# A change to a kernel

A Trainium2 kernel in raw Bass. Each change is traced through the code before it is run; then its result is given, and at the end why.

## The inputs

From the reference program:

~~~python
D_MODEL = 1024
BATCH = 1
SEQ = 256
DEPTH = 2
F32 = jnp.float32
CHUNK = 64
N_EVEN = (DEPTH + 1) // 2
N_ODD = DEPTH // 2
NORM_EPS = 1e-6
A_Q_HEADS = 8
A_KV_HEADS = 2
A_GROUP = A_Q_HEADS // A_KV_HEADS
A_HEAD_DIM = D_MODEL // 16
A_WINDOW = 128
A_WINDOW_CHUNKS = A_WINDOW // CHUNK
B_HEADS = 4
B_DK = D_MODEL // 8
B_DV = D_MODEL // 8
C_HEADS = 8
C_DK = D_MODEL // 16
C_DV = D_MODEL // 16
C_CONV = 4
D_HEADS = 4
D_DK = D_MODEL // 16
D_DV = D_MODEL // 8
ROPE_BASE = 10000.0
MOE_GROUPS = 4
MOE_EXPERTS_PER_GROUP = 8
MOE_TOP_K = 2
MOE_HIDDEN = D_MODEL // 8
EVEN_SPLITS = (A_Q_HEADS * A_HEAD_DIM, A_KV_HEADS * A_HEAD_DIM, A_KV_HEADS * A_HEAD_DIM,
               B_HEADS * B_DK, B_HEADS * B_DK, B_HEADS * B_DV, B_HEADS * B_DV)
EVEN_IN = sum(EVEN_SPLITS)
EVEN_MIX = A_Q_HEADS * A_HEAD_DIM + B_HEADS * B_DV
C_QKV = C_HEADS * (2 * C_DK + C_DV)
ODD_IN = sum(ODD_SPLITS)
ODD_MIX = C_HEADS * C_DV + D_HEADS * D_DV
~~~

The reference program's inputs, by name, type and shape:

~~~text
x: float32 [1, 256, 1024]
mix_norm: float32 [2, 1024]
moe_norm: float32 [2, 1024]
ev_w_in: float32 [1, 1024, 2816]
ev_w_out: float32 [1, 1024, 1024]
a_q_gain: float32 [1, 64]
a_k_gain: float32 [1, 64]
a_sinks: float32 [1, 8]
b_lb_logits: float32 [3, 512]
b_out_gain: float32 [1, 128]
od_w_in: float32 [1, 1024, 3600]
od_w_out: float32 [1, 1024, 1024]
c_conv_w: float32 [1, 4, 1536]
c_a_log: float32 [1, 8]
c_dt_bias: float32 [1, 8]
c_out_gain: float32 [1, 64]
d_out_gain: float32 [1, 4, 128]
d_out_bias: float32 [1, 4, 128]
moe_w_rg: float32 [2, 1024, 4]
moe_b_rg: float32 [2, 4]
moe_w_re: float32 [2, 1024, 32]
moe_b_re: float32 [2, 32]
moe_w_gate: float32 [2, 4, 8, 1024, 128]
moe_w_up: float32 [2, 4, 8, 1024, 128]
moe_w_down: float32 [2, 4, 8, 128, 1024]
~~~

## The kernel

This version passes the check below. Parts that the changes do not touch are left out, as marked.

~~~python
from contextlib import ExitStack
import numpy as np
import concourse.bass as bass
from concourse import mybir
F32 = mybir.dt.float32
F32R = mybir.dt.float32r
U8 = mybir.dt.uint8
ALU = mybir.AluOpType
ACT = mybir.ActivationFunctionType
AX = mybir.AxisListType.X
P = 128
T = 256
NT = T // P
D = 1024
KT = D // P
CH = 64
# ... lines 17 to 24 left out
C_ID, C_TRIU, C_SLOW, C_STRIU, C_ONES, C_NEG, C_IOTA = (i * P for i in range(7))
# ... lines 26 to 34 left out
LEVELS = (1, 2, 4, 8, 16, 32, 64)
# ... lines 36 to 42 left out
def constant_table():
    c = np.zeros((P, C_END), np.float32)
    s, t = np.arange(P)[:, None], np.arange(P)[None, :]
# ... lines 46 to 50 left out
    c[:, C_NEG:C_NEG + P] = np.where(s <= t, 0.0, NEG)
    c[:, C_IOTA:C_IOTA + P] = t
    tt = np.arange(T)[None, :]
    for h in range(4):
        log_gamma = np.log(1.0 - 2.0 ** (-5.0 - h))
        dec = np.where(tt >= s, np.exp(np.maximum(tt - s, 0) * log_gamma), 0.0) * 64.0 ** -0.5
        c[:, C_DEC + h * T:C_DEC + (h + 1) * T] = dec
    freq = (10000.0 ** (-np.arange(0, 64, 2, dtype=np.float32) / 64)).astype(np.float32)
    for i in range(NT):
        ang = (np.arange(P, dtype=np.float32)[:, None] + i * P) * freq[None, :]
        c[:, C_COS + 32 * i:C_COS + 32 * (i + 1)] = np.cos(ang)
        c[:, C_SIN + 32 * i:C_SIN + 32 * (i + 1)] = np.sin(ang)
    c[:, C_SEL] = np.arange(P) < 64
    c[:, C_SEL + 1] = np.arange(P) >= 64
    c[:, C_LOW8:C_LOW8 + 64] = (np.arange(8)[None, :] < np.arange(8)[:, None]).ravel()
    c[:, C_LOW4:C_LOW4 + 16] = (np.arange(4)[None, :] < np.arange(4)[:, None]).ravel()
    c[:, C_HEAD:C_HEAD + 512] = np.arange(512)[None, :] // 64 == np.arange(P)[:, None]
    c[:, C_BLK:C_BLK + 4] = np.arange(4)[None, :] == np.arange(P)[:, None] // CAP
# ... lines 69 to 76 stand in the diff
ODD_CHUNKS = [("feat", 0, 384), ("feat", 384, 384), ("feat", 768, 384), ("feat", 1152, 384),
              ("tok", 1920, 384), ("tok", 2304, 384), ("tok", 2688, 384), ("tok", 3072, 384),
              ("tok", 1536, 384), ("tok", 3456, 144)]
# ... lines 80 to 85 left out
def program(nc, x, mix_norm, moe_norm, ev_w_in, ev_w_out, a_q_gain, a_k_gain, a_sinks, b_lb_logits,
# ... lines 87 to 90 left out
    with ctx:
        base = (nc.sbuf_base + 31) // 32 * 32
        top = [base]
        def at(name, shape, off, dt=F32):
            return nc.alloc_sbuf_tensor_at(name, shape, dt, offset=off)
# ... lines 96 to 109 left out
        CT = sb("CT", [P, C_END])
        MK = sb("MK", [P, len(LEVELS), P], U8)
        MKC = sb("MKC", [P, 6, CH], U8)
# ... lines 113 to 119 left out
        gb = top[0]
        top[0] += D * 4
        DGR = at("DGR", [P, NT, P], gb)
# ... lines 123 to 127 left out
        ident = CT[:, C_ID:C_ID + P]
        def mask(level):
            return MK[:, level, :]
# ... lines 131 to 140 left out
        ht = m.at
        HTH = m.take("HTH", [P, KT, T], F32R)
        HTL = m.take("HTL", [P, KT, T], F32R)
# ... lines 144 to 150 stand in the diff
        TB = m.take("TB", [P, NT, 1024])
        TQ = m.take("TQ", [P, 4, T])
# ... lines 153 to 158 left out
        ML = m.take("ML", [P, 2, 4 * T])
        PTS = at("PTS", [P, NT, 8, P], mix + (2 * 768 + 2 * 1024 + 4 * T) * 4)
# ... lines 161 to 165 left out
        SQA = at("SQA", [P, NT, 640], hh)
        KD = at("KD", [P, NT, 2, 2, 64], hh + NT * 640 * 4)
        SB = at("SB", [P, NT, 8, P], hh)
        SQB = at("SQB", [P, NT, 4, P], gb)
        VS = ROWS[:, :]
        m = Map(mix, END)
        TM = m.take("TM", [P, NT, 2064])
        cb = m.at
        CB = m.take("CB", [P, 12, T + 4])
# ... lines 175 to 177 left out
        U = m.take("U", [P, NT, 8, 64])
        R1 = m.take("R1", [P, 8, 64])
# ... lines 180 to 191 stand in the diff
        QTD = at("QTD", [P, 4, T], ub)
        m = Map(ov, ov + 2 * UNITS * UNIT * 4)
        QRD = m.take("QRD", [P, NT, 8, 64])
        TMP = m.take("TMP", [P, NT, 8, 64])
        SQD = m.take("SQD", [P, NT, 512])
        ATD = m.take("ATD", [P, 4, 384])
        SPW = at("SPW", [P, 3 * D], gb)
        m = Map(ht + 8192, hh)
        PTR = m.take("PTR", [P, QUADS, T], F32R)
        HL = at("HL", [P, NT, D], hh, F32R)
        m = Map(mix, END)
# ... lines 203 to 217 left out
        PS = ctx.enter_context(nc.psum_tensor("PS", [P, 8, 512], F32))
        sems = {}
        cnt = {}
        def sem(name):
            if name not in sems:
                sems[name] = ctx.enter_context(nc.semaphore(name))
            return sems[name]
        def done(ins, name, n=1):
            ins.then_inc(sem(name), n)
            cnt[name] = cnt.get(name, 0) + n
            return cnt[name]
        def linker(eng, name):
            def link(ins, also=None):
                if also is not None:
                    eng.wait_ge(sem(also), done(ins, also))
                else:
                    eng.wait_ge(sem(name), done(ins, name))
# ... lines 235 to 282 left out
        D_PIECES = [(0, 2, 6), (1, 3, 7)]
        C_PIECES = [(2, 0, 0), (3, 1, 1)]
        def residual_ready(eng, n, tile=1):
# ... lines 286 to 288 left out
            else:
                eng.wait_ge(sem("proj_ev"), outs_before[layer, "out", 2] + 1 + tile)
# ... lines 291 to 309 left out
        def _(sp):
# ... lines 311 to 329 left out
            def chunks_in(l, what):
                w = (w_in if what == "in" else w_out)[l]
                for c, (_, c0, n) in enumerate(CHUNKS[l] if what == "in" else OUT_CHUNKS):
# ... lines 333 to 341 left out
                    src = w[0, :, c0:c0 + n].rearrange("(k p) n -> p k n", p=P)
                    if i == 0:
                        sp.dma_start(raw[:, 0:2], src[:, 0:2]).then_inc(sem("first"), 16)
                        raw, src = raw[:, 2:], src[:, 2:]
                    sp.dma_start(raw, src).then_inc(sem(f"landed{s}"), 16)
            def experts_in(l):
                def load(kind, q, j, m):
                    g, e = divmod(4 * q + j, E)
                    if m < 2:
                        src = (moe_w_gate, moe_w_up)[m][l, g, e].rearrange("(p k) f -> p (k f)", p=P)
                        sp.dma_start(gate_up_raw(q, j)[:, m * D:(m + 1) * D], src).then_inc(sem(f"{kind}{q % 2}"), 16)
# ... lines 353 to 450 left out
            for i in range(NT):
                for b in range(2):
# ... lines 453 to 456 left out
                    cs = slice(512 * b, 512 * b + 512)
                    sp.dma_start(ov_[:, i, cs], X[:, i, cs]).then_inc(sem("out"), 16)
# ... lines 459 to 491 left out
        def project(pe, layer, what, c):
            kind, _, w = (CHUNKS[layer] if what == "in" else OUT_CHUNKS)[c]
            n_out = NT if kind == "tok" else w // P
            if bank_free(layer, what, c, n_out):
                pe.wait_ge(sem("proj_ev"), bank_free(layer, what, c, n_out))
# ... lines 497 to 500 left out
        def project_unit(pe, layer, what, c, j):
# ... lines 502 to 510 left out
                for kk in range(2):
                    k = 2 * j + kk
                    for n in range(n_out):
# ... lines 514 to 518 left out
                        else:
                            cs = slice(n * P, (n + 1) * P)
# ... lines 521 to 551 left out
        def rsqrt(pool, link, name, out, ss, tmp, scale, n=1, rows=slice(0, P)):
# ... lines 553 to 558 left out
        proj_total = {0: outs_before[0, "out", 0], 1: outs_before[1, "out", 0]}
        N_PAR = 17
        @block.gpsimd
        def _(pool):
# ... lines 563 to 566 left out
            def param(dst, src):
                pool.dma_start(dst, src).then_inc(sem("par_in"), 16)
# ... lines 569 to 580 left out
            pool.dma_start(MKF[:, :, :], masks).then_inc(sem("mk_in"), 16)
# ... lines 582 to 594 left out
            n_par += param(RB[:, :, 0:G], moe_b_rg.rearrange("(o l) n -> o l n", o=1).to_broadcast([P, 2, G]))
            n_par += param(RB[:, :, G:], moe_b_re.rearrange("(o l) n -> o l n", o=1).to_broadcast([P, 2, G * E]))
            for l in range(2):
                pool.dma_start(RW[:, l, :, 0:G], moe_w_rg[l].rearrange("(k p) n -> p k n", p=P)).then_inc(sem("rw_in"), 16)
# ... lines 599 to 608 stand in the diff
            pool.wait_ge(sem("pt"), 2)
            for l in range(2):
# ... lines 611 to 614 left out
            for L in range(2, 9):
                if L == 6:
                    pool.wait_ge(sem("sumsq"), 1)
                    rsqrt(pool, link, "root", ARS, ASS, ASS, 1.0 / 64)
# ... lines 619 to 621 left out
                if L <= 6:
# ... lines 623 to 626 left out
                    ref = v[:, :, h - 1:h].to_broadcast([P, n, h])
                    done(nc.gpsimd.tensor_tensor(out=dv[:, :, h:], in0=v[:, :, h:], in1=ref, op=ALU.subtract), "b_d")
                    done(nc.gpsimd.tensor_tensor(out=dv[:, :, 0:h], in0=ref, in1=v[:, :, 0:h], op=ALU.subtract), "b_d")
                elif L == 7:
                    v, dv = (a.rearrange("p (n c) -> p n c", c=P) for a in (bf, d))
                    done(nc.gpsimd.tensor_copy(dv[:, :, CH:], v[:, :, CH:]), "b_d")
                    done(nc.gpsimd.tensor_tensor(out=dv[:, :, 0:CH], in0=v[:, :, CH - 1:CH].to_broadcast([P, 8, CH]),
                                                 in1=v[:, :, 0:CH], op=ALU.subtract), "b_d")
                else:
                    v, dv = LB[:, :, :], d.rearrange("p (h t) -> p h t", h=4)
                    sh = [P, 4, CH]
                    bl = BL01.unsqueeze(2)
                    link(nc.gpsimd.tensor_tensor(out=bl, in0=v[:, :, 63:64], in1=v[:, :, 127:128], op=ALU.add))
                    nc.gpsimd.tensor_copy(dv[:, :, 128:192], v[:, :, 128:192])
                    nc.gpsimd.tensor_tensor(out=dv[:, :, 192:256], in0=v[:, :, 192:256],
                                            in1=v[:, :, 191:192].to_broadcast(sh), op=ALU.add)
                    done(nc.gpsimd.tensor_tensor(out=dv[:, :, 64:128], in0=v[:, :, 127:128].to_broadcast(sh),
                                                 in1=v[:, :, 64:128], op=ALU.subtract), "b_d")
                    done(nc.gpsimd.tensor_tensor(out=dv[:, :, 0:64], in0=bl.to_broadcast(sh),
                                                 in1=v[:, :, 0:64], op=ALU.subtract), "b_d")
            for i in range(NT):
                pool.wait_ge(sem("sumsq"), 2 + i)
                b4 = slice(4 * i, 4 * i + 4)
                rsqrt(pool, link, "root", BRS[:, b4], BSS[:, b4], BSS[:, b4], 1.0 / 128)
# ... lines 651 to 659 left out
            pool.dma_start(DG[:, :], d_out_gain.rearrange("o h n -> o (h n)")[0].partition_broadcast(P)).then_inc(sem("dg_in"), 16)
            pool.dma_start(DB[:, :], d_out_bias.rearrange("o h n -> o (h n)")[0].partition_broadcast(P)).then_inc(sem("dg_in"), 16)
# ... lines 662 to 668 stand in the diff
            xr = TM[:, :, 528:1040].rearrange("p i (h n) -> p i h n", n=64)
            x1, x2 = xr[:, :, :, 0:32], xr[:, :, :, 32:64]
            cos, sin = (CT[:, c:c + 64].rearrange("p (i n) -> p i n", i=2).unsqueeze(2).to_broadcast([P, 2, 8, 32])
# ... lines 672 to 681 left out
            pool.wait_ge(sem("sumsq"), 4)
            link(nc.gpsimd.tensor_tensor(out=CRK, in0=CSS, in1=NH[:, 0:32], op=ALU.pow))
# ... lines 684 to 696 stand in the diff
                done(nc.gpsimd.tensor_tensor(out=COS_[:, c4], in0=COS_[:, c4], in1=NH[:, 0:4], op=ALU.pow), "root")
            if stop == 3:
# ... lines 699 to 701 left out
        def _(act):
            link = linker(act, "act_step")
            def norm(n):
                for i in range(NT):
                    if n == 0:
                        act.wait_ge(sem(f"x_in{i}"), 16)
                        done(nc.scalar.activation(H[:, i, :], X[:, i, :], ACT.Square, scale=1.0 / 32,
                                                  accum_out=MSQ[:, 2 * i:2 * i + 1]), "ms")
                        continue
                    for b in range(2):
                        act.wait_ge(sem("comb_x"), 4 * PARTS - 3 + 2 * i + b)
                        cs = slice(512 * b, 512 * b + 512)
                        done(nc.scalar.activation(H[:, i, cs], X[:, i, cs], ACT.Square, scale=1.0 / 32,
                                                  accum_out=MSQ[:, 2 * i + b:2 * i + b + 1]), "ms")
            def norm_hi(layer, kb):
                for k in (2 * kb, 2 * kb + 1):
                    act.wait_ge(sem("hT_ps"), 12 * layer + k + 1)
                    done(nc.scalar.activation(HTH[:, k, :], PS[:, NORM_BANK[k], 0:T], ACT.Copy,
                                              scale=GC[:, KT * layer + k:KT * layer + k + 1]), "hT_hi")
            def lhs_hi(n, pieces):
                for at, kb, bank in pieces:
                    act.wait_ge(sem("hT_ps"), 12 * (n // 2) + 8 + at + 1)
                    done(nc.scalar.activation(HTH[:, 2 * kb:2 * kb + 2, :], PS[:, bank, :].rearrange("p (k t) -> p k t", k=2),
                                              ACT.Copy), "hT_hi")
# ... lines 726 to 762 left out
            def out_split(layer, n):
                c, j = OUT_UNITS[layer][n]
                split_hi(act, slot_of[layer, "out", c], j)
            def router_input(l):
# ... lines 767 to 771 left out
                def squares(c):
                    _, c0, w = OUT_CHUNKS[c]
                    for i in range(NT):
                        act.wait_ge(sem("proj_ev"), outs_before[l, "out", c] + i + 1)
# ... lines 776 to 791 left out
            def moe(l):
# ... lines 793 to 795 left out
                def gathered(g):
                    w = T if g < G else SPILL
                    for u in range(5):
                        t = 5 * ((G + 1) * l + NTH[g]) + u
                        act.wait_ge(sem("g_ps"), t + 1)
                        src = PS[:, 6 + t % 2, :]
# ... lines 802 to 858 left out
            act.wait_ge(sem("pt"), done(nc.scalar.activation(GC, PS[:, 7, 0:2 * KT], ACT.Copy), "pt"))
# ... lines 860 to 871 left out
            def log_forget():
                act.wait_ge(sem("proj_ev"), outs_before[0, "in", 3])
# ... lines 874 to 880 left out
            def qk_squares():
                act.wait_ge(sem("proj_ev"), outs_before[0, "in", 5])
# ... lines 883 to 891 left out
            def swapped_values():
                act.wait_ge(sem("proj_ev"), outs_before[0, "in", 5])
# ... lines 894 to 903 left out
            def probs_T(i):
                act.wait_ge(sem("a_PT"), 2 * i + 2)
                b = (4, 2)[i]
                done(nc.scalar.activation(PTS[:, i, :, :], PS[:, b:b + 2, :].rearrange("p a (h t) -> p (a h) t", t=P), ACT.Copy),
                     "a_PTS")
            def own_state():
                act.wait_ge(sem("b_cp"), 7)
                act.wait_ge(sem("b_mm"), 8)
                done(nc.scalar.activation(AT[0:64, :, :, CH:].rearrange("p i h t -> p (i h) t"),
                                          PS[0:64, 7, :].rearrange("p (n t) -> p n t", n=8), ACT.Copy), "b_off")
            def first_state():
                act.wait_ge(sem("b_mm"), 9)
                done(nc.scalar.activation(AXB[:, :, :], PS[:, 6, :].rearrange("p (h t) -> p h t", h=4), ACT.Copy), "b_off")
            def squares(i):
                act.wait_ge(sem("b_O"), i + 1)
                done(nc.scalar.activation(SQB[:, i, :, :], PS[:, 7 - i, :].rearrange("p (h n) -> p h n", h=4), ACT.Square), "b_sq")
            def output_gate():
                act.wait_ge(sem("proj_ev"), proj_total[0])
# ... lines 922 to 926 left out
            evacuate(0, 2)
            split(3, 3)
# ... lines 929 to 935 stand in the diff
            split(5, 2, 3)
            b_exp(3)
# ... lines 938 to 985 left out
            def layer1_early(c):
                if 2 <= c < 6:
                    conv_tanh(c - 2)
                if c == 6:
# ... lines 990 to 994 left out
                    done(nc.scalar.activation(SQC[:, :, :], SL[:, 0:8, :], ACT.Square), "c_sqc")
# ... lines 996 to 1002 left out
            def layer1_middle(c, j):
                if (c, j) == (8, 1):
                    for b in range(2):
                        act.wait_ge(sem("d_T"), b + 1)
                        done(nc.scalar.activation(QTD[:, 2 * b:2 * b + 2, :], PS[:, 6 + b, :].rearrange("p (a t) -> p a t", a=2),
                                                  ACT.Copy), "d_QT")
            in_projection(1, len(CHUNKS[1]), layer1_early, layer1_middle)
            evacuate(1, len(CHUNKS[1]) - 1)
# ... lines 1011 to 1028 stand in the diff
                done(nc.scalar.activation(U[:, i, 4 * g:4 * g + 4, :],
                                          PS[:, 2 * i + g, o:o + 256].rearrange("p (h n) -> p h n", h=4), ACT.Copy), "c_Us")
            def squares(i, g, n):
# ... lines 1032 to 1056 stand in the diff
            solved(1, 0, 3)
            squares(1, 0, 2)
            out_split(1, 2)
            solved(1, 1, 4)
            squares(0, 1, 3)
            out_split(1, 3)
            squares(1, 1, 4)
            lhs_hi(3, C_PIECES[0:1])
            out_split(1, 4)
            out_split(1, 5)
            lhs_hi(3, C_PIECES[1:2])
            for n in range(6, 12):
                out_split(1, n)
# ... lines 1070 to 1074 left out
        def _(dve):
# ... lines 1076 to 1099 left out
            def lhs_lo(n, pieces):
                for at, kb, bank in pieces:
                    dve.wait_ge(sem("hT_hi"), 12 * (n // 2) + 8 + at + 1)
                    done(tt(HTL[:, 2 * kb:2 * kb + 2, :], PS[:, bank, :].rearrange("p (k t) -> p k t", k=2),
                            HTH[:, 2 * kb:2 * kb + 2, :].bitcast(F32), SUB), "hT_lo")
# ... lines 1105 to 1114 left out
            def out_split(layer, n):
                c, j = OUT_UNITS[layer][n]
                split_lo(dve, slot_of[layer, "out", c], j)
# ... lines 1118 to 1135 left out
            def moe(l):
# ... lines 1137 to 1241 left out
                def y_lo(t):
                    for b in range(2):
                        dve.wait_ge(sem("y_hi"), 2 * (PARTS * l + t) + b + 1)
                        cs = slice(512 * b, 512 * b + 512)
# ... lines 1246 to 1315 left out
            def keys_and_queries():
                dve.wait_ge(sem("proj_ev"), outs_before[0, "in", 3])
# ... lines 1318 to 1322 left out
            def first_factors():
                dve.wait_ge(sem("b_rst"), 1)
                m1 = odd(ML[:, 1, :])
# ... lines 1326 to 1340 left out
            def normed_keys():
                dve.wait_ge(sem("root"), 1)
# ... lines 1343 to 1377 left out
            def b_place(L):
# ... lines 1379 to 1382 left out
                m1 = mask(L - 1).rearrange("p (m c) -> p m c", c=c)[:, :, c // 2:]
# ... lines 1384 to 1389 left out
            def gated_rows(i):
                dve.wait_ge(sem("root"), 2 + i)
# ... lines 1392 to 1454 left out
            def conv(c):
                dve.wait_ge(sem("proj_ev"), outs_before[1, "in", c] + 3)
                for tap in range(4):
                    for b in range(3 * c, 3 * c + 3):
                        w = PT[:, tap * 12 + b:tap * 12 + b + 1]
                        src = CB[:, b, tap:tap + T]
# ... lines 1461 to 1477 left out
            def layer1_small(c):
                if c == 5:
                    dve.wait_ge(sem("proj_ev"), outs_before[1, "in", 5])
# ... lines 1481 to 1489 left out
                if c == 7:
# ... lines 1491 to 1499 left out
                    link(tt(BCOL[:, 0:16], PS[:, 6, 0:16], SPL, ADD), also="c_rb")
                    link(tt(BCOL[:, 16:24], PS[:, 6, 16:24], SPL[:, 0:8], SUB), also="c_rb")
                if c == 8:
                    dve.wait_ge(sem("c_row"), 1)
                    rows = [PS[:, 4 + 2 * i:6 + 2 * i, :].rearrange("p a (h t) -> p (a h) t", t=P) for i in range(2)]
                    tri = [GA[:, :, 0:P], GA[:, :, 2 * P:3 * P]]
                    for i in range(NT):
                        link(tt(tri[i], rows[i], bc(BCOL[:, 8 * i:8 * i + 8], 2, [P, 8, P]), SUB), also="c_ga")
                    done(tt(GA[:, :, P:2 * P], rows[1], bc(BCOL[:, 16:24], 2, [P, 8, P]), ADD), "c_ga")
# ... lines 1509 to 1511 left out
            def negated(g):
                dve.wait_ge(sem("c_kk"), g + 1)
                if g:
                    done(stt(NTD[:, 6:8, :], PS[:, 2:4, 0:384], -1.0, GA[:, 6:8, :], MUL, MUL), "c_nt")
# ... lines 1516 to 1537 stand in the diff
                hs = slice(2 * r, 2 * r + 2)
                done(tt(ATD[:, hs, 0:T], PS[:, 6:8, 0:T], dec[:, hs, :], MUL), "d_at")
                done(tt(ATD[:, hs, T:384], PS[:, 6:8, T:384], dec[:, hs, 0:P], MUL), "d_at")
            def query_scores(r):
                dve.wait_ge(sem("c_qkp"), r + 1)
                hs = slice(2 * r, 2 * r + 2)
                done(tt(GA[:, hs, :], PS[:, 6:8, 0:384], GA[:, hs, :], MUL), "c_at")
            def residue(g, n):
                dve.wait_ge(sem("c_R"), n)
                hs = slice(4 * g, 4 * g + 4)
                done(tt(R1[:, hs, :], PS[:, 2 + g, 0:256].rearrange("p (h n) -> p h n", h=4), VB[:, 1, hs, :], ADD), "c_R1")
# ... lines 1549 to 1553 left out
            def gated(i, g, n):
                dve.wait_ge(sem("root"), 5 + n)
                cs = slice(256 * g, 256 * g + 256)
                c4 = COS_[:, 8 * g + 4 * i:8 * g + 4 * i + 4]
                link(tt(sc[:, i, cs].rearrange("p (h n) -> p h n", n=64), out_ps(i, g).rearrange("p (h n) -> p h n", n=64),
                        bc(c4, 2, [P, 4, 64]), MUL))
                done(tt(TM[:, i, cs], sc[:, i, cs], SG[:, i, cs], MUL), "mix")
            o8 = PS[:, 6:8, :].rearrange("p i (h n) -> p (i h) n", n=P)
            xc8 = QRD[:, :, :, :].rearrange("p i h n -> p (i h n)").rearrange("p (a n) -> p a n", n=P)
            xc2 = QRD[:, :, :, :].rearrange("p i h n -> p i (h n)")
            tg = TMP[:, :, :, :].rearrange("p i h n -> p i (h n)")
            g16 = SG[:, :, :].rearrange("p i (h n) -> p (i h) n", n=64)
# ... lines 1566 to 1621 stand in the diff
            out_split(1, 2)
            gated(1, 0, 2)
            norm_sum(0, 1, 3)
            out_split(1, 3)
            lhs_lo(3, C_PIECES[0:1])
# ... lines 1627 to 1629 left out
            out_split(1, 4)
            out_split(1, 5)
            lhs_lo(3, C_PIECES[1:2])
            out_split(1, 6)
            out_split(1, 7)
            out_split(1, 8)
            out_split(1, 9)
            out_add(1, 0)
            out_split(1, 10)
            out_split(1, 11)
# ... lines 1640 to 1645 left out
        def _(pe):
            mm = nc.tensor.matmul
            def transposes(b, dst_src, name):
                for dst, src in dst_src:
# ... lines 1650 to 1705 left out
            def moe(l):
# ... lines 1707 to 1715 left out
                pe.wait_ge(sem("proj_ev"), outs_before[l, "out", 2] + NT)
# ... lines 1717 to 1855 left out
            def units(c, *js):
                for j in js:
                    if j == 0:
                        pe.wait_ge(sem("proj_ev"), bank_free(0, "in", c, NT))
# ... lines 1860 to 1896 left out
            def q_T(n):
                if n == 0:
                    pe.wait_ge(sem("b_cp"), 1)
                pe.wait_ge(sem("proj_ev"), outs_before[0, "in", 4 + n])
# ... lines 1901 to 1907 left out
            def scores(i):
                pe.wait_ge(sem("a_QT"), 3)
                if i:
                    pe.wait_ge(sem("proj_ev"), outs_before[0, "in", 7])
# ... lines 1912 to 1933 left out
            def attention_T():
                pe.wait_ge(sem("a_PTS"), 2)
                pe.wait_ge(sem("a_vs"), 2)
                pe.wait_ge(sem("proj_ev"), proj_total[0])
# ... lines 1938 to 1948 left out
            def recurrence_out(i):
                pe.wait_ge(sem("b_off"), 2)
                for h in range(4):
                    hs = slice(h * P, (h + 1) * P)
# ... lines 1953 to 1994 left out
            pe.wait_ge(sem("mix"), 2)
# ... lines 1996 to 2001 left out
            pe.wait_ge(sem("proj_ev"), outs_before[0, "out", 1])
            router_T(0, (0, 1, 2))
            out_units(0, (10, 11))
            pe.wait_ge(sem("proj_ev"), outs_before[0, "out", 2])
# ... lines 2006 to 2057 left out
            def retention_scores(r):
                if r:
                    pe.wait_ge(sem("d_at"), 2 * r)
                for h in (2 * r, 2 * r + 1):
                    rows = slice(64 * (h % 2), 64 * (h % 2) + 64)
                    k, q = QTD[rows, 2 + h // 2, :], QTD[rows, h // 2, :]
# ... lines 2064 to 2066 left out
            def retention_out():
                pe.wait_ge(sem("d_at"), 4)
                for i in range(NT):
                    for h in range(4):
                        hs, vs = slice(h * P, (h + 1) * P), slice(1040 + h * P, 1040 + (h + 1) * P)
                        last = mm(PS[:, 6 + i, hs], ATD[:, h, 256 * i:256 * i + P], TM[:, i, vs], start=True, stop=i == 0)
                        if i:
                            last = mm(PS[:, 6 + i, hs], ATD[:, h, P:2 * P], TM[:, 0, vs], start=False, stop=True)
                    done(last, "d_O")
            def values_T():
                pe.wait_ge(sem("d_xc"), 1)
                for i in range(NT):
                    for j in range(4):
                        last = nc.tensor.transpose(PS[:, 6 + i, j * P:(j + 1) * P], SL[:, 8 + j, i * P:(i + 1) * P], ident)
                done(last, "c_vt")
            def query_scores(r):
                if r == 0:
                    pe.wait_ge(sem("c_vb"), 2)
                else:
                    pe.wait_ge(sem("c_at"), r)
                for h in (2 * r, 2 * r + 1):
                    rows = slice(64 * (h % 2), 64 * (h % 2) + 64)
                    k, q = SL[rows, 4 + h // 2, :], SL[rows, h // 2, :]
                    mm(PS[:, 6 + h % 2, 0:T], k[:, 0:P], q, start=True, stop=True)
# ... lines 2091 to 2140 stand in the diff
                for h in range(4 * g, 4 * g + 4):
                    last = mm(PS[:, 2 + g, (h % 4) * 64:(h % 4) * 64 + 64], NTD[:, h, P:2 * P], U[:, 0, h, :], start=True, stop=True)
                done(last, "c_R")
            def second_rows(g):
                pe.wait_ge(sem("c_R1"), g + 1)
                solved(1, g, R1[:, :, :])
            def outputs(i, g, n):
                pe.wait_ge(sem("c_Us"), n)
                pe.wait_ge(sem("c_at"), 2 * g + 2)
                for h in range(4 * g, 4 * g + 4):
                    o = out_ps(i, g)[:, (h % 4) * 64:(h % 4) * 64 + 64]
                    last = mm(o, GA[:, h, P * i:P * i + P], U[:, 0, h, :], start=True, stop=i == 0)
                    if i:
                        last = mm(o, GA[:, h, 2 * P:], U[:, 1, h, :], start=False, stop=True)
                done(last, "c_O")
            def mixed(i, k):
                return TM[:, i, k * P:(k + 1) * P] if k < 4 else TM[:, i, 1552 + (k - 4) * P:1552 + (k - 3) * P]
# ... lines 2158 to 2187 stand in the diff
            outputs(0, 1, 2)
            second_rows(1)
            out_units(1, (1,))
            outputs(1, 1, 4)
            lhs(mixed, lambda i: pe.wait_ge(sem("mix"), 3 + i), C_PIECES[0:1])
            pe.wait_ge(sem("hT_lo"), 15)
            out_units(1, (2, 3, 4))
            lhs(mixed, lambda i: pe.wait_ge(sem("mix"), 5 + i), C_PIECES[1:2])
# ... lines 2196 to 2198 left out
            pe.wait_ge(sem("proj_ev"), outs_before[1, "out", 1])
            router_T(1, (0, 1, 2))
            out_units(1, (8, 9, 10, 11))
            pe.wait_ge(sem("proj_ev"), outs_before[1, "out", 2])
# ... lines 2203 to 2210 left out
def kernel(**inputs):
# ... lines 2212 to 2214 left out
    arrays = {name: np.ascontiguousarray(inputs[name]) for name in INPUTS}
# ... lines 2216 to 2222 left out
~~~

## The check

Each version is built for the chip and then run in the instruction-level simulator with its race detector on. The run must end, and the outputs must be finite and agree with the reference within bounds. A version can fail by a data race, a semaphore race, a deadlock, NaN or inf, wrong values, a read of memory that it has not written, or a refusal by the build. The simulator fills memory that was never written with NaN and refuses most reads of bytes that still belong to an earlier tile.

## Change 1, to the kernel above

~~~diff
--- before.py
+++ after.py
@@ -69,8 +69,10 @@
     return c
 def level_masks():
     s, t = np.arange(P)[:, None], np.arange(P)[None, :]
-    return np.stack([(s // (2 * h) == t // (2 * h)) & (s % (2 * h) < h) & (t % (2 * h) >= h)
-                     for h in LEVELS], 1).astype(np.float32)
+    upper = np.stack([(s // (2 * h) == t // (2 * h)) & (s % (2 * h) < h) & (t % (2 * h) >= h) for h in LEVELS], 1)
+    lower = np.stack([upper[0:CH, n, 0:CH].T for n in range(6)], 1)
+    lower = np.concatenate([lower, lower], 0).reshape(P, 3, P)
+    return np.concatenate([upper, lower], 1).astype(np.float32)
 EVEN_CHUNKS = [("feat", 768, 384), ("feat", 1152, 384), ("feat", 1536, 256),
                ("tok", 0, 384), ("tok", 384, 384),
                ("tok", 1792, 384), ("tok", 2176, 384), ("tok", 2560, 256)]
@@ -144,7 +146,7 @@
         hh = m.at
         H = m.take("H", [P, NT, D])
         mix = m.at
-        MKF = at("MKF", [P, len(LEVELS), P], mix)
+        MKF = at("MKF", [P, len(LEVELS) + 3, P], mix)
         m = Map(mix, END)
         TA = m.take("TA", [P, NT, 768])
         GR = at("GR", [P, P], m.at)
@@ -180,12 +182,12 @@
         DG = m.take("DG", [P, 512])
         DB = m.take("DB", [P, 512])
         SG = at("SG", [P, NT, 512], hh)
-        YS = at("YS", [P, NT, 8, 64], hh + 4096)
         GA = at("GA", [P, 8, 384], cb)
         SQC = at("SQC", [P, 8, T], cb)
-        XC = at("XC", [P, NT, 8, 64], ht)
-        QC = at("QC", [P, NT, 8, 64], ht + 8192)
-        YC = at("YC", [P, NT, 8, 64], gb)
+        UT = at("UT", [P, 3, 8, P], ht)
+        XC = at("XC", [P, 2, 384], ht + 4096)
+        QC = at("QC", [P, 2, 8, 64], ht + 12288)
+        YC = at("YC", [P, 8, NT, 64], gb)
         NTD = at("NTD", [P, 8, 384], base + NTD_SLOT * SLOT * 4)
         QRE = at("QRE", [P, NT, 8, 64], hh)
         TRE = at("TRE", [P, NT, 8, 64], hh + 4096)
@@ -599,10 +601,9 @@
                 pool.dma_start(RW[:, l, :, G:], moe_w_re[l].rearrange("(k p) n -> p k n", p=P)).then_inc(sem("rw_in"), 16)
             assert n_par == N_PAR
             pool.wait_ge(sem("mk_in"), 16)
-            link(nc.gpsimd.tensor_copy(MK[:, :, :], MKF[:, :, :]), also="mask")
-            for c in range(2):
-                rows = slice(CH * c, CH * c + CH)
-                link(nc.gpsimd.tensor_copy(MKC[rows, :, :], MKF[rows, 0:6, rows]), also="mask")
+            link(nc.gpsimd.tensor_copy(MK[:, :, :], MKF[:, 0:len(LEVELS), :]), also="mask")
+            link(nc.gpsimd.tensor_copy(MKC[:, :, :].rearrange("p l t -> p (l t)"),
+                                       MKF[:, len(LEVELS):, :].rearrange("p l t -> p (l t)")), also="mask")
             link(nc.gpsimd.memset(RST[:, :], 1.0))
             done(nc.gpsimd.memset(RST[:, :].rearrange("p (c t) -> p c t", t=CH)[:, :, 0:1], 0.0), "b_rst")
             pool.wait_ge(sem("rw_in"), 64)
@@ -662,7 +663,7 @@
             for c in range(2):
                 rows = slice(CH * c, CH * c + CH)
                 pool.wait_ge(sem("hT_ps"), 20)
-                link(nc.gpsimd.tensor_copy(YC[rows, :, :, :].rearrange("p i h t -> p (i h) t"),
+                link(nc.gpsimd.tensor_copy(YC[rows, :, :, :].rearrange("p h i t -> p (h i) t"),
                                            bc(ident[rows, rows], 1, [CH, 16, CH])), also="c_yi")
             pool.wait_ge(sem("hT_lo"), 12)
             pool.wait_ge(sem("proj_ev"), outs_before[1, "in", 6])
@@ -684,13 +685,13 @@
             pk = (a.rearrange("p (i n) -> p i n", i=2)[:, :, 8:16] for a in (CSS, CRK))
             done(nc.gpsimd.tensor_tensor(out=SVC.rearrange("p (i n) -> p i n", i=2), in0=next(pk), in1=next(pk), op=ALU.mult),
                  "root")
+            pool.wait_ge(sem("root"), 4)
+            pool.wait_ge(sem("proj_ev"), proj_total[1])
+            for i in range(NT):
+                link(nc.gpsimd.memset(UT[CH:P, 2 * i, :, 0:CH], 0.0), also="c_uz")
             pool.wait_ge(sem("sumsq"), 5)
             rsqrt(pool, link, "root", DRS, DSS, DSS, 1.0 / 128)
             pool.wait_ge(sem("root"), 5)
-            for g in range(2):
-                hs = slice(4 * g, 4 * g + 4)
-                pool.wait_ge(sem(f"c_Y{g}"), 5)
-                link(nc.gpsimd.tensor_copy(YS[CH:P, :, hs, :], YC[CH:P, :, hs, :]), also="c_ys")
             for n in range(4):
                 pool.wait_ge(sem("sumsq"), 6 + n)
                 c4 = slice(4 * n, 4 * n + 4)
@@ -929,7 +930,7 @@
             split(4, 0, 1)
             log_forget()
             split(4, 2, 3)
-            act.wait_ge(sem("mask"), 3)
+            act.wait_ge(sem("mask"), 2)
             evacuate(0, 3)
             split(5, 0, 1)
             b_exp(2)
@@ -1011,18 +1012,18 @@
             act.wait_ge(sem("proj_ev"), proj_total[1])
             chunk_done(act, 1, "in", len(CHUNKS[1]) - 1)
             act.wait_ge(sem("hT_lo"), 12)
-            def heads(a, g):
-                return a[:, :, 4 * g:4 * g + 4, :]
-            def level_ps(b, g):
-                return PS[:, b + g, :].rearrange("p (i h t) -> p i h t", i=2, h=4)
             def inverse_X(g, L):
-                rows = slice(0, P if L < 6 else CH)
                 act.wait_ge(sem(f"c_T{g}"), L)
-                done(nc.scalar.activation(heads(XC, g)[rows], level_ps(0, g)[rows], ACT.Copy), f"c_X{g}")
-            def inverse_Q(g, L):
-                rows = slice(0 if L < 6 else CH, P)
-                act.wait_ge(sem(f"c_Q{g}"), L)
-                done(nc.scalar.activation(heads(QC, g)[rows], level_ps(2, g)[rows], ACT.Copy), f"c_Qs{g}")
+                done(nc.scalar.activation(XC[:, g, :], PS[:, g, 0:384], ACT.Copy), f"c_X{g}")
+            def inverse_last_Q(g):
+                act.wait_ge(sem(f"c_Q{g}"), 1)
+                done(nc.scalar.activation(QC[CH:P, g, :, :], PS[CH:P, 2 + 2 * g, :].rearrange("p (n t) -> p n t", n=8), ACT.Copy),
+                     f"c_Qs{g}")
+            def inverse_upper(g, c):
+                act.wait_ge(sem(f"c_T{g}"), 6)
+                rows = slice(CH * c, CH * c + CH)
+                done(nc.scalar.activation(UT[rows, 0::2, 4 * g:4 * g + 4, rows],
+                                          PS[rows, g, :].rearrange("p (h i t) -> p i h t", h=4, i=2), ACT.Copy), f"c_Qs{g}")
             def solved(i, g, n):
                 act.wait_ge(sem("c_U"), n)
                 o = 256 * i
@@ -1032,25 +1033,31 @@
                 act.wait_ge(sem("c_O"), n)
                 done(nc.scalar.activation(sc[:, i, 256 * g:256 * g + 256], out_ps(i, g), ACT.Square), "c_osq")
             inverse_X(0, 1)
+            inverse_X(0, 2)
             inverse_X(1, 1)
-            inverse_Q(0, 1)
-            inverse_Q(1, 1)
             done(nc.scalar.activation(SG[:, :, :], TM[:, :, 0:512], ACT.Tanh, scale=0.5), "gate_t")
             done(nc.scalar.activation(TMP[:, :, :, :].rearrange("p i h n -> p i (h n)"), TM[:, :, 1552:2064], ACT.Tanh,
                                       scale=0.5), "gate_t")
-            for L in range(2, 7):
-                inverse_X(0, L)
-                inverse_X(1, L)
-                inverse_Q(0, L)
-                inverse_Q(1, L)
-                if L == 2:
-                    act.wait_ge(sem("d_xc"), 1)
-                    done(nc.scalar.activation(SQD[:, :, :], QRD[:, :, :, :].rearrange("p i h n -> p i (h n)"), ACT.Square), "d_sq")
+            inverse_X(0, 3)
+            inverse_X(1, 2)
+            act.wait_ge(sem("d_xc"), 1)
+            done(nc.scalar.activation(SQD[:, :, :], QRD[:, :, :, :].rearrange("p i h n -> p i (h n)"), ACT.Square), "d_sq")
+            inverse_X(0, 4)
+            inverse_X(1, 3)
+            inverse_X(0, 5)
+            inverse_X(1, 4)
+            inverse_last_Q(0)
+            inverse_upper(0, 1)
+            inverse_X(1, 5)
+            inverse_upper(0, 0)
+            inverse_last_Q(1)
+            inverse_upper(1, 1)
+            solved(0, 0, 1)
+            inverse_upper(1, 0)
+            solved(0, 1, 2)
             act.wait_ge(sem("d_mix"), 1)
             act.wait_ge(sem("d_O"), 2)
             out_split(1, 0)
-            solved(0, 0, 1)
-            solved(0, 1, 2)
             lhs_hi(3, D_PIECES)
             out_split(1, 1)
             squares(0, 0, 1)
@@ -1516,22 +1523,30 @@
                     done(stt(NTD[:, 4:6, :], PS[:, 4:6, 0:384], -1.0, GA[:, 4:6, :], MUL, MUL), "c_nt")
                 else:
                     done(stt(NTD[:, 0:4, :], PS[:, 4:8, 0:384], -1.0, GA[:, 0:4, :], MUL, MUL), "c_nt")
-                dve.wait_ge(sem("c_nt"), 2 * g + 1)
-                hs = slice(4 * g, 4 * g + 4)
-                for c in range(2):
-                    rows = slice(CH * c, CH * c + CH)
-                    src = NTD[rows, hs, :].rearrange("p h (a t) -> p h a t", t=CH)[:, :, c::4, :]
-                    done(nc.vector.copy_predicated(YC[rows, :, hs, :].rearrange("p i h t -> p h i t"),
-                                                   MKC[rows, 0, :].unsqueeze(1).unsqueeze(1).to_broadcast([CH, 4, 2, CH]), src), "c_ones")
+            def placed(g, L, b):
+                c = 2 ** (L + 1)
+                for half in range(2):
+                    cols = slice(32 * half, 32 * half + 32)
+                    to = YC[:, 4 * g:4 * g + 4, :, cols].rearrange("p h i (m c) -> p (h i) m c", c=c)[:, :, :, 0:c // 2]
+                    m1 = MKC[:, L, cols].rearrange("p (m c) -> p m c", c=c)[:, :, 0:c // 2]
+                    z = PS[:, b, 0:128].rearrange("p (n m c) -> p n m c", n=8, c=c // 2)
+                    done(nc.vector.copy_predicated(to, m1.unsqueeze(1).to_broadcast([P, 8, 32 // c, c // 2]), z), f"c_Y{g}")
+            def first_level(g):
+                dve.wait_ge(sem(f"c_N{g}"), 1)
+                placed(g, 0, g)
             def inverse_level(g, L):
                 dve.wait_ge(sem(f"c_Z{g}"), L)
-                z = PS[:, 4 + g, :].rearrange("p (i h t) -> p i h t", i=2, h=4)
                 hs = slice(4 * g, 4 * g + 4)
-                if L < 6:
-                    done(nc.vector.copy_predicated(YC[:, :, hs, :],
-                                                   MKC[:, L, :].unsqueeze(1).unsqueeze(1).to_broadcast([P, 2, 4, CH]), z), f"c_Y{g}")
+                if L < 5:
+                    placed(g, L, 2 + 2 * g)
+                elif L == 5:
+                    m1 = MKC[:, L, 0:32].unsqueeze(1).to_broadcast([P, 4, 32])
+                    for i in range(NT):
+                        z = PS[:, 2 + 2 * g + i, 0:128].rearrange("p (h c) -> p h c", h=4)
+                        done(nc.vector.copy_predicated(YC[:, hs, i, 0:32], m1, z), f"c_Y{g}")
                 else:
-                    done(nc.vector.tensor_copy(YS[0:CH, :, hs, :], z[0:CH]), f"c_Y{g}")
+                    z = PS[0:CH, 3 + 2 * g, :].rearrange("p (h i t) -> p i h t", h=4, i=2)
+                    done(nc.vector.tensor_copy(UT[0:CH, 0::2, hs, CH:P], z), "c_ys")
             dec = CT[:, C_DEC:C_DEC + 4 * T].rearrange("p (h t) -> p h t", h=4)
             def retention_scores(r):
                 dve.wait_ge(sem("d_S"), r + 1)
@@ -1566,56 +1581,58 @@
             dve.wait_ge(sem("c_gexp"), 1)
             dve.wait_ge(sem("unit_lo"), slot_units[slot_of[1, "in", len(CHUNKS[1]) - 1]])
             dve.wait_ge(sem("c_yi"), 2)
-            dve.wait_ge(sem("mask"), 3)
+            dve.wait_ge(sem("mask"), 2)
             negated(0)
             dve.wait_ge(sem("proj_ev"), proj_total[1])
             chunk_done(dve, 1, "in", len(CHUNKS[1]) - 1)
             retention_scores(0)
+            first_level(0)
             negated(1)
             retention_scores(1)
             inverse_level(0, 1)
+            first_level(1)
+            inverse_level(0, 2)
             inverse_level(1, 1)
             dve.wait_ge(sem("d_O"), 2)
             link(total(DMU, o8))
             link(ts(DMU, DMU, 1.0 / P, MUL))
             done(tt(xc8, o8, bc(DMU, 2, [P, 8, P]), SUB), "d_xc")
-            inverse_level(0, 2)
+            inverse_level(0, 3)
             inverse_level(1, 2)
             dve.wait_ge(sem("root"), 4)
             dve.wait_ge(sem("c_vt"), 1)
             for i in range(NT):
                 done(tt(VB[:, i, :, :], PS[:, 6 + i, :].rearrange("p (h n) -> p h n", h=8),
                         bc(SVC[:, 8 * i:8 * i + 8], 2, [P, 8, 64]), MUL), "c_vb")
+            inverse_level(0, 4)
+            inverse_level(1, 3)
             dve.wait_ge(sem("d_sq"), 1)
             done(total(DSS, SQD[:, :, :].rearrange("p i (h n) -> p (i h) n", n=P)), "sumsq")
-            inverse_level(0, 3)
-            inverse_level(1, 3)
             query_scores(0)
+            inverse_level(0, 5)
+            inverse_level(1, 4)
+            query_scores(1)
             dve.wait_ge(sem("root"), 5)
             link(tt(xc8, xc8, bc(DRS, 2, [P, 8, P]), MUL))
+            inverse_level(0, 6)
+            inverse_level(1, 5)
+            query_scores(2)
             dve.wait_ge(sem("dg_in"), 32)
             link(tt(xc2, xc2, bc(DG[:, :], 1, [P, 2, 512]), MUL))
-            inverse_level(0, 4)
-            inverse_level(1, 4)
-            query_scores(1)
+            inverse_level(1, 6)
+            query_scores(3)
             link(tt(xc2, xc2, bc(DB[:, :], 1, [P, 2, 512]), ADD))
+            residue(0, 1)
             dve.wait_ge(sem("gate_t"), 2)
             link(stt(tg, tg, 1.0, TM[:, :, 1552:2064], ADD, MUL))
-            inverse_level(0, 5)
-            inverse_level(1, 5)
             done(stt(TM[:, :, 1552:2064], xc2, 0.5, tg, MUL, MUL), "d_mix")
-            query_scores(2)
+            residue(1, 2)
+            out_split(1, 0)
+            lhs_lo(3, D_PIECES)
             dve.wait_ge(sem("gate_t"), 1)
             link(stt(SG[:, :, :], SG[:, :, :], 1.0, TM[:, :, 0:512], ADD, MUL))
-            inverse_level(0, 6)
-            inverse_level(1, 6)
-            query_scores(3)
             link(stt(g16, g16, 0.5, bc(CGAIN, 1, [P, 16, 64]), MUL, MUL))
-            out_split(1, 0)
-            lhs_lo(3, D_PIECES)
-            residue(0, 1)
             out_split(1, 1)
-            residue(1, 2)
             norm_sum(0, 0, 1)
             norm_sum(1, 0, 2)
             gated(0, 0, 1)
@@ -2091,50 +2108,83 @@
                     last = mm(PS[:, 6 + h % 2, T:384], k[:, P:T], q[:, P:T], start=True, stop=True)
                 done(last, "c_qkp")
             low, high = halves = [slice(0, CH), slice(CH, P)]
-            def where(b, i, h):
-                return b + h // 4, slice(256 * i + CH * (h % 4), 256 * i + CH * (h % 4) + CH)
             def group(g):
-                return [(i, h) for i in range(NT) for h in range(4 * g, 4 * g + 4)]
-            def inverse_T(g, L):
-                if L == 1:
-                    pe.wait_ge(sem("c_ones"), 2 * g + 2)
+                return [(i, h) for h in range(4 * g, 4 * g + 4) for i in range(NT)]
+            quarters = [slice(32 * q, 32 * q + 32) for q in range(4)]
+            def first_half(a, L):
+                return a.rearrange("p (m c) -> p m c", c=2 ** (L + 1))[:, :, 0:2 ** L]
+            def key_block(q, i, h):
+                return NTD[quarters[q], h, 256 * i + 32 * q:256 * i + 32 * q + 32]
+            def inverse_block(q, i, h):
+                return YC[quarters[q], h, i, 32 * (q % 2):32 * (q % 2) + 32]
+            def inverse_N(g):
+                pe.wait_ge(sem("c_nt"), 2 * g + 1)
+                for n, (i, h) in enumerate(group(g)):
+                    for q, rows in enumerate(quarters):
+                        last = mm(PS[rows, g, 16 * n:16 * n + 16], key_block(q, i, h), first_half(ident[rows, rows], 0),
+                                  start=True, stop=True)
+                done(last, f"c_N{g}")
+            def strip(c, i):
+                return slice(CH * c + 32 * i, CH * c + 32 * i + 32)
+            def inverse_TQ(g, L):
+                pe.wait_ge(sem(f"c_Y{g}"), 2 * L)
+                if L < 5:
+                    for n, (i, h) in enumerate(group(g)):
+                        for q, rows in enumerate(quarters):
+                            mm(PS[rows, g, 32 * n:32 * n + 32], inverse_block(q, i, h), ident[rows, rows], start=True, stop=True)
+                    for n, (i, h) in enumerate(group(g)):
+                        o = 256 + 16 * n
+                        for q, rows in enumerate(quarters):
+                            last = mm(PS[rows, g, o:o + 16], key_block(q, i, h), first_half(inverse_block(q, i, h), L),
+                                      start=True, stop=True)
                 else:
-                    pe.wait_ge(sem(f"c_Y{g}"), L - 1)
-                for i, h in group(g):
-                    b, cs = where(0, i, h)
-                    for rows in halves if L < 6 else (low,):
-                        last = mm(PS[rows, b, cs], YC[rows, i, h, :], ident[rows, rows], start=True, stop=True)
+                    for i, h in group(g):
+                        o = CH * (h % 4)
+                        for c, rows in enumerate(halves):
+                            mm(PS[strip(c, i), g, o:o + CH], YC[rows, h, i, 32:64], ident[rows, rows], start=True, stop=True)
+                    for i, h in group(g):
+                        o = 256 + 32 * (h % 4)
+                        for c, rows in enumerate(halves):
+                            b = 256 * i + CH * c + 32
+                            last = mm(PS[strip(c, i), g, o:o + 32], NTD[rows, h, b:b + 32], YC[rows, h, i, 0:32], start=True, stop=True)
                 done(last, f"c_T{g}")
-            def inverse_Q(g, L):
+            def inverse_Z(g, L):
                 pe.wait_ge(sem(f"c_X{g}"), L)
-                for i, h in group(g):
-                    b, cs = where(2, i, h)
-                    if L < 6:
+                for n, (i, h) in enumerate(group(g)):
+                    if L < 5:
+                        for q, rows in enumerate(quarters):
+                            last = mm(PS[rows, 2 + 2 * g, 16 * n:16 * n + 16], XC[rows, g, 32 * n:32 * n + 32],
+                                      XC[rows, g, 256 + 16 * n:256 + 16 * n + 16], start=True, stop=True)
+                    else:
+                        o = h % 4
                         for c, rows in enumerate(halves):
-                            last = mm(PS[rows, b, cs], NTD[rows, h, 256 * i + CH * c:256 * i + CH * c + CH], XC[rows, i, h, :],
-                                      start=True, stop=True)
-                    else:
-                        last = mm(PS[high, b, cs], NTD[low, h, 256 * i + CH:256 * i + P], XC[low, i, h, :], start=True, stop=True)
+                            last = mm(PS[rows, 2 + 2 * g + i, 32 * o:32 * o + 32], XC[strip(c, i), g, CH * o:CH * o + CH],
+                                      XC[strip(c, i), g, 256 + 32 * o:256 + 32 * o + 32], start=True, stop=True)
+                done(last, f"c_Z{g}")
+            def inverse_last(g):
+                pe.wait_ge(sem(f"c_Y{g}"), 12)
+                for n, (i, h) in enumerate(group(g)):
+                    last = mm(PS[high, 2 + 2 * g, CH * n:CH * n + CH], NTD[low, h, 256 * i + CH:256 * i + P], YC[low, h, i, :],
+                              start=True, stop=True)
                 done(last, f"c_Q{g}")
-            def inverse_Z(g, L):
-                pe.wait_ge(sem(f"c_Qs{g}"), L)
-                for i, h in group(g):
-                    b, cs = where(4, i, h)
-                    if L < 6:
-                        for rows in halves:
-                            last = mm(PS[rows, b, cs], QC[rows, i, h, :], YC[rows, i, h, :], start=True, stop=True)
-                    else:
-                        last = mm(PS[low, b, cs], QC[high, i, h, :], YC[high, i, h, :], start=True, stop=True)
+                for n, (i, h) in enumerate(group(g)):
+                    for rows in halves:
+                        last = mm(PS[rows, g, CH * n:CH * n + CH], YC[rows, h, i, :], ident[rows, rows], start=True, stop=True)
+                done(last, f"c_T{g}")
+            def inverse_last_Z(g):
+                pe.wait_ge(sem(f"c_Qs{g}"), 2)
+                for n, (i, h) in enumerate(group(g)):
+                    last = mm(PS[low, 3 + 2 * g, CH * n:CH * n + CH], QC[high, g, n, :], UT[high, 2 * i, h, CH:P], start=True, stop=True)
                 done(last, f"c_Z{g}")
             def solved(i, g, rhs):
                 for h in range(4 * g, 4 * g + 4):
                     hs = slice(256 * i + (h % 4) * 64, 256 * i + (h % 4) * 64 + 64)
-                    mm(PS[low, 2 * i + g, hs], YC[low, i, h, :], rhs[low, h, :], start=True, stop=True)
-                    last = mm(PS[high, 2 * i + g, hs], YS[:, i, h, :], rhs[:, h, :], start=True, stop=True)
+                    last = mm(PS[:, 2 * i + g, hs], UT[:, 2 * i, h, :], rhs[:, h, :], start=True, stop=True)
                 done(last, "c_U")
             def first_rows(g):
+                pe.wait_ge(sem("c_uz"), 2)
                 pe.wait_ge(sem("c_ys"), g + 1)
-                pe.wait_ge(sem(f"c_Y{g}"), 6)
+                pe.wait_ge(sem(f"c_Qs{g}"), 3)
                 solved(0, g, VB[:, 0, :, :])
             def residue(g, n):
                 pe.wait_ge(sem("c_Us"), n)
@@ -2158,30 +2208,49 @@
             pe.wait_ge(sem("c_nt"), 1)
             retention_scores(0)
             pe.wait_ge(sem("proj_ev"), proj_total[1])
+            inverse_N(0)
             key_scores(1)
+            inverse_TQ(0, 1)
             retention_scores(1)
-            pe.wait_ge(sem("c_nt"), 3)
-            for L in range(1, 7):
-                inverse_T(0, L)
-                inverse_T(1, L)
-                inverse_Q(0, L)
-                inverse_Q(1, L)
-                if L == 1:
-                    retention_out()
-                inverse_Z(0, L)
-                inverse_Z(1, L)
-                if L == 2:
-                    values_T()
-                if L >= 3:
-                    query_scores(L - 3)
+            pe.wait_ge(sem("c_nt"), 2)
+            inverse_Z(0, 1)
+            inverse_N(1)
+            inverse_TQ(0, 2)
+            inverse_TQ(1, 1)
+            retention_out()
+            inverse_Z(0, 2)
+            inverse_Z(1, 1)
+            inverse_TQ(0, 3)
+            inverse_TQ(1, 2)
+            inverse_Z(0, 3)
+            inverse_Z(1, 2)
+            values_T()
+            inverse_TQ(0, 4)
+            inverse_TQ(1, 3)
+            inverse_Z(0, 4)
+            inverse_Z(1, 3)
+            query_scores(0)
+            inverse_TQ(0, 5)
+            inverse_TQ(1, 4)
+            inverse_Z(0, 5)
+            inverse_Z(1, 4)
+            query_scores(1)
+            inverse_last(0)
+            inverse_TQ(1, 5)
+            inverse_last_Z(0)
+            inverse_Z(1, 5)
+            query_scores(2)
+            inverse_last(1)
             first_rows(0)
+            query_scores(3)
+            inverse_last_Z(1)
+            residue(0, 1)
             first_rows(1)
             pe.wait_ge(sem("c_at"), 4)
+            outputs(0, 0, 1)
+            second_rows(0)
+            residue(1, 2)
             lhs(mixed, lambda i: pe.wait_ge(sem("d_mix"), 1), D_PIECES)
-            residue(0, 1)
-            outputs(0, 0, 1)
-            residue(1, 2)
-            second_rows(0)
             outputs(1, 0, 3)
             pe.wait_ge(sem("hT_lo"), 14)
             out_units(1, (0,))
~~~

### Trace

1. Hunks in order.
- `level_masks` appends three 128-column planes holding six transposed 64x64 masks. `MKF` grows to 10 planes.
- `YS` goes. `UT`, `XC` and `QC` share `ht`; `YC` becomes `[P, 8, NT, 64]`.
- Pool: `MKC` is filled by one copy, so "mask" totals 2. The `YC` identity view is reordered. The `YS` copies go and two `UT` memsets ("c_uz") come.
- ACT: mask wait 2; new `inverse_X`, `inverse_last_Q`, `inverse_upper` and a new order.
- DVE: `placed`, `first_level`, new `inverse_level`, new order; "c_ys" now comes from DVE.
- PE: `inverse_N`, `inverse_TQ`, `inverse_Z`, `inverse_last`, `inverse_last_Z`, `solved`, new order on banks 0-7.

2. Masks. `lower` is `[64, 6, 64]`, stacked to 128 rows. 6*64 = 384 = 3*128, so the reshape holds, and the copy flattens both sides to 384. `MKF` is 10*512 = 5120 bytes at `mix`, inside `TA` (2*768*4 = 6144). The writer of `TA` waits `act.wait_ge(sem("mask"), 2)`, and two links increment it. The printed waits agree with the new total.

3. Does the overlay on `ht` collide? `UT` is 12288 bytes; `XC` occupies ht+4096 to ht+7168, which is plane 1. `UT` is accessed only at `0::2` and `2 * i`, planes 0 and 2. `QC` takes ht+12288 to ht+16384, ending at `hh`. `D_PIECES` later write HTH k 4-7 over `XC` and HTL k 4-7 over `QC`. They follow transposes that PE issues after `inverse_last_Z(1)`, and matmuls complete in program order. `C_PIECES` write planes 0 and 2 after `second_rows(1)`. The memsets wait for `proj_total[1]`, past the last projection read of HTH/HTL.

4. Early PSUM use. `negated(0)` makes c_nt 1; `negated(1)` makes 2 (banks 2-3 read) and 3 (banks 4-5 read). `inverse_N(0)` waits 1 and writes bank 0 after `proj_total[1]`. `inverse_Z(0, 1)` writes bank 2 after `c_nt` 2. `inverse_N(1)` waits 3, before bank 4 is first used. These are ordered.

5. Level counts. `placed` increments c_Y twice: `first_level` gives 2, levels 1-4 give 10, level 5 gives 12. `inverse_TQ(g, L)` waits 2, 4, ..., 10 and `inverse_last` waits 12. c_X runs 1-5. c_T reaches 5, then 6 from `inverse_last`. c_Z reaches 5, then 6 from `inverse_last_Z`. c_Qs takes 1 from `inverse_last_Q` and 2 from `inverse_upper`. `inverse_last_Z` waits 2, which covers QC and the high block; `first_rows` waits 3. The numbers match.

6. Do row tiles meet in one bank and quadrant? The Trainium skill's PSUM page warns of this collision. For L < 5 each quarter writes its own quadrant. At L = 5 the transposes go from half c to strip (c, i), all distinct quadrants; in `inverse_Z` the strips (c, 0) and (c, 1) would share quadrants but use banks `2 + 2 * g + i`. No two meet.

7. Middle algebra, L = 2. `XC` holds Y transposed in 256 columns and 8*16 columns of the product, 384 in all. Z is Y(-L)Y on first-half columns. `placed` with c = 8 sees `[P, 8, 4, 4]` for destination, mask and z; `(h i)` merges because h steps 128 and i steps 64. The order n = 2*(h%4) + i of `group` matches. Level 5 gives `[P, 4, 32]` on all three operands. Both agree.

8. Level 6, transposes and Q. `inverse_last` writes column block n = 2*(h%4) + i in banks g and 2+2g. `inverse_upper` reads `"p (h i t) -> p i h t"` into `UT[rows, 0::2, 4 * g:4 * g + 4, rows]`: both `[64, 2, 4, 64]`. `QC[CH:P, g, :, :]` and its source are both `[64, 8, 64]`. Equal.

9. Level 6, the final block. `inverse_last_Z` writes `PS[low, 3 + 2 * g, CH * n:...]` in the same n order. DVE then forms `z = PS[0:CH, 3 + 2 * g, :].rearrange("p (h i t) -> p h i t", h=4, i=2)`, shape `[64, 4, 2, 64]`. The copy is `tensor_copy(UT[0:CH, 0::2, hs, CH:P], z)`. The destination takes planes 0 and 2 first and then four heads: `[64, 2, 4, 64]`. Does a rearrange on either side swap i and h? None does; the operands disagree in two dimensions. The ACT twin in step 8 has the swap, this line lacks it.

10. Consequence. Streamed in flat order, the source sequence (h0,i0), (h0,i1), (h1,i0), (h1,i1) would land in (i0,h0), (i0,h1), (i0,h2), (i0,h3). Head 1 of tile 0 would receive head 0 of tile 1, and `solved` would multiply a wrong off-diagonal block, giving finite wrong values. If shapes are compared, the instruction is refused when traced. The Trainium skill does not say which. The printed code at most hints at comparison and does not settle it: step 2's copy flattens both sides where 6x64 and 3x128 are split differently, and elementwise operands elsewhere carry explicit `unsqueeze` and `to_broadcast`, but broadcasts would be needed for equal element counts too.

11. Remaining order. PE runs `residue(0, 1)` before `first_rows(1)`; its c_Us 1 comes from ACT `solved(0, 0, 1)`, which precedes `inverse_upper(1, 0)` and needs only c_U 1 and c_T1 6, both earlier on PE. `inverse_last_Z(1)` needs `inverse_upper(1, 1)`, also before it on ACT. DVE `query_scores(3)` needs c_qkp 4, issued before `inverse_last_Z(1)`; yet DVE places `inverse_level(1, 6)` ahead of it, and that needs c_Z1 6, which PE gives without c_at 4. No cycle. `out_ps` and the loader's waits are left out.

12. Weighing. Semaphores, overlays and banks hold on the printed lines. The `UT` copy is wrong on every schedule. The forecast is refusal at build over the unequal operand shapes; wrong values is the close second if only element counts are compared. Passing would need a swap that no line supplies.

Verdict before the run: the build refuses it (chance of passing: 4 in 100).

### Result

The version passed the check. It also gave the right result on a Trainium2 chip.

## Why change 1 passed

A near version failed with a data race:

~~~text
PsumBankConflict: PSUM bank conflict (core 0): DVE READ(PS) and the earlier PE WRITE(PS) both use PSUM bank 4, partitions 0-31, and nothing orders them: the earlier instruction is PE instruction #3086 and engine DVE is only synchronized with PE instructions through #3073.
Prior Instruction I-6536 :  PE Matmult out=[dt.float32@PS_set+2144:[[4096, 64], [1, 32]]] in=[dt.float32@XC_100_set+736:[[768, 32], [1, 32]], dt.float32@XC_100_set+576:[[768, 32], [1, 64]]] start_tensor_calc=True stop_tensor_calc=True tile_size=(32, 64) tile_position=(0, 0) 
[cut]
~~~

From that version to this one:

~~~diff
--- before.py
+++ after.py
@@ -1018,5 +1018,5 @@
             def inverse_last_Q(g):
                 act.wait_ge(sem(f"c_Q{g}"), 1)
-                done(nc.scalar.activation(QC[CH:P, g, :, :], PS[CH:P, 2 + g, :].rearrange("p (n t) -> p n t", n=8), ACT.Copy),
+                done(nc.scalar.activation(QC[CH:P, g, :, :], PS[CH:P, 2 + 2 * g, :].rearrange("p (n t) -> p n t", n=8), ACT.Copy),
                      f"c_Qs{g}")
             def inverse_upper(g, c):
@@ -1546,5 +1546,5 @@
                         done(nc.vector.copy_predicated(YC[:, hs, i, 0:32], m1, z), f"c_Y{g}")
                 else:
-                    z = PS[0:CH, 4 + g, :].rearrange("p (h i t) -> p i h t", h=4, i=2)
+                    z = PS[0:CH, 3 + 2 * g, :].rearrange("p (h i t) -> p i h t", h=4, i=2)
                     done(nc.vector.tensor_copy(UT[0:CH, 0::2, hs, CH:P], z), "c_ys")
             dec = CT[:, C_DEC:C_DEC + 4 * T].rearrange("p (h t) -> p h t", h=4)
@@ -2165,5 +2165,5 @@
                 pe.wait_ge(sem(f"c_Y{g}"), 12)
                 for n, (i, h) in enumerate(group(g)):
-                    last = mm(PS[high, 2 + g, CH * n:CH * n + CH], NTD[low, h, 256 * i + CH:256 * i + P], YC[low, h, i, :],
+                    last = mm(PS[high, 2 + 2 * g, CH * n:CH * n + CH], NTD[low, h, 256 * i + CH:256 * i + P], YC[low, h, i, :],
                               start=True, stop=True)
                 done(last, f"c_Q{g}")
@@ -2175,5 +2175,5 @@
                 pe.wait_ge(sem(f"c_Qs{g}"), 2)
                 for n, (i, h) in enumerate(group(g)):
-                    last = mm(PS[low, 4 + g, CH * n:CH * n + CH], QC[high, g, n, :], UT[high, 2 * i, h, CH:P], start=True, stop=True)
+                    last = mm(PS[low, 3 + 2 * g, CH * n:CH * n + CH], QC[high, g, n, :], UT[high, 2 * i, h, CH:P], start=True, stop=True)
                 done(last, f"c_Z{g}")
             def solved(i, g, rhs):
~~~

The riskiest place is level 6 of group 0, where the near version made two groups share PSUM bank 4 at different levels. PE issues `inverse_last_Z(0)` and then `inverse_Z(1, 5)`. DVE `inverse_level(0, 6)` waits only for c_Z0 = 6, which `inverse_last_Z(0)` signals, so nothing holds `inverse_Z(1, 5)` back from that read.

The near version put the level 6 result in bank `4 + g`, which is bank 4 for g = 0. The message's write starts at 2144 = 4*512 + 96, and its inputs start at XC 576 = 384 + 192 and 736 = 384 + 352. That is `inverse_Z(1, 5)` with h = 7, i = 0, c = 0, into bank `2 + 2 * g + i` = 4. The DVE read is `inverse_level(0, 6)`, whose z stood there: #3086 is 13 after #3073, and the matmul named is the thirteenth of `inverse_Z(1, 5)`, which PE issues right after `inverse_last_Z(0)`.

Now `PS[low, 3 + 2 * g, ...]` and z `PS[0:CH, 3 + 2 * g, :]` use bank 3 for group 0 and bank 5 for group 1. `inverse_Z(1, 5)` writes banks 4 and 5. Bank 3 was last written by `inverse_Z(0, 5)`, and `inverse_last(0)` waits c_Y0 = 12 for its reads. Before reusing banks 2 and 3, PE waits in `first_rows(0)` for c_ys.

The deciding rule, that two engines on one bank and quadrant need an order, stands in the message and in the Trainium skill's PSUM page.

The trace in hindsight. The forecast was wrong. Step 9 misread `z = PS[0:CH, 3 + 2 * g, :].rearrange("p (h i t) -> p i h t", h=4, i=2)` as shape `[64, 4, 2, 64]`. The right side of the pattern puts i before h, so z is `[64, 2, 4, 64]`, the same as `UT[0:CH, 0::2, hs, CH:P]`. The line has the very swap that step 8 credited to `inverse_upper`, whose pattern is identical. Step 10 built a refusal or wrong values on this, and step 12's "wrong on every schedule" falls with it; the passing version has no such fault.

The bank hazard was not traced either. Step 6 saw that `inverse_Z` uses `2 + 2 * g + i`, but only for row tiles within one call. Step 11 checked PE and DVE order for cycles, not which bank DVE was still reading when `inverse_Z(1, 5)` issued. Listing `3 + 2 * g` against `2 + 2 * g + i` would have closed it. The counts in steps 3 to 5 recount correctly.

To carry over. When two interleaved groups share PSUM banks, list for each level the bank written, the bank still being read by another engine, and the wait between them. Read a rearrange's shape from the right side of its pattern before comparing operands.
